# A change to a kernel

A Trainium2 kernel in Tile for eight cores. Each change is traced through the code before it is run; then its result is given, and at the end why.

## The inputs

From the reference program:

~~~python
D_MODEL = 1024
BATCH = 1
SEQ = 2048
DEPTH = 1
EXPAND = 2
D_MIX = EXPAND * D_MODEL
D_CONV = D_MIX // 2
D_LRU = D_MIX - D_CONV
N_CONV_HEADS = 8
N_LRU_HEADS = 16
LRU_HEAD_DIM = D_LRU // N_LRU_HEADS
SHORT_CONV_WIDTH = 3
LRU_CONV_WIDTH = 4
RG_LRU_C = 8.0
RMS_EPS = 1e-6
IN_COLS = 4 * D_CONV + 2 * D_LRU
kernel_name = "hymba_shortconv_rglru_hybrid"
_drawn_inputs = setup_float32
def setup_float32(seed: int = 0) -> dict:
    key = jax.random.key(0)
    ks = jax.random.split(key, 16)
    f32 = jnp.float32
    x = jax.random.normal(ks[0], (BATCH, SEQ, D_MODEL), f32)
    ln_g = 1.0 + 0.02 * jax.random.normal(ks[1], (D_MODEL,), f32)
    w_in = jax.random.normal(ks[2], (D_MODEL, IN_COLS), f32) * D_MODEL ** -0.5
    conv_w = jax.random.normal(ks[3], (SHORT_CONV_WIDTH, D_CONV), f32) * SHORT_CONV_WIDTH ** -0.5
    lru_conv_w = jax.random.normal(ks[4], (LRU_CONV_WIDTH, D_LRU), f32) * LRU_CONV_WIDTH ** -0.5
    lru_conv_b = 0.02 * jax.random.normal(ks[5], (D_LRU,), f32)
    w_a = jax.random.normal(ks[6], (N_LRU_HEADS, LRU_HEAD_DIM, LRU_HEAD_DIM), f32) * LRU_HEAD_DIM ** -0.5
    b_a = 0.02 * jax.random.normal(ks[7], (D_LRU,), f32)
    w_i = jax.random.normal(ks[8], (N_LRU_HEADS, LRU_HEAD_DIM, LRU_HEAD_DIM), f32) * LRU_HEAD_DIM ** -0.5
    b_i = 0.02 * jax.random.normal(ks[9], (D_LRU,), f32)
    a_init = jax.random.uniform(ks[10], (D_LRU,), f32, minval=0.9, maxval=0.999)
    lam = jnp.log(a_init) - jnp.log1p(-a_init)
    conv_out_g = 1.0 + 0.02 * jax.random.normal(ks[11], (D_CONV,), f32)
    lru_out_g = 1.0 + 0.02 * jax.random.normal(ks[12], (D_LRU,), f32)
    w_out = jax.random.normal(ks[13], (D_MIX, D_MODEL), f32) * D_MIX ** -0.5
    final_g = 1.0 + 0.02 * jax.random.normal(ks[14], (D_MODEL,), f32)
    return {"x": x, "ln_g": ln_g, "w_in": w_in, "conv_w": conv_w,
            "lru_conv_w": lru_conv_w, "lru_conv_b": lru_conv_b,
            "w_a": w_a, "b_a": b_a, "w_i": w_i, "b_i": b_i, "lam": lam,
            "conv_out_g": conv_out_g, "lru_out_g": lru_out_g,
            "w_out": w_out, "final_g": final_g}
def setup_float32(seed=0):
    import zlib
    import numpy as np
    out = dict(_drawn_inputs(seed))
    spreads = {}
    factors = {'ln_g': 2.87,
     'b_a': 8.0,
     'b_i': 8.0,
     'conv_out_g': 32.34,
     'lru_out_g': 32.691,
     'final_g': 8.26,
     'lru_conv_b': 3.058}
    for name, (base, spread) in spreads.items():
        noise = np.random.default_rng([zlib.crc32(name.encode()), seed]).standard_normal(out[name].shape)
        drawn = base * np.exp(spread * noise) if base else spread * noise
        out[name] = __import__('jax').numpy.asarray(drawn.astype(out[name].dtype))
    for name, factor in factors.items():
        out[name] = (out[name] * factor).astype(out[name].dtype)
    return out
def setup_inputs():
    return {k: jnp.asarray(v).astype(jnp.bfloat16) for k, v in setup_float32(0).items()}
~~~

## The kernel

This version passes the check below.

~~~python
from contextlib import ExitStack
import ml_dtypes
import numpy as np
import concourse.bass as bass
from concourse import mybir
from concourse.masks import make_identity
from concourse.libnrt import PhysicalAddress, get_dma_mask_from_physical, logical_to_physical_core_id
ACT = mybir.ActivationFunctionType
ALU = mybir.AluOpType
AX = mybir.AxisListType
BF = mybir.dt.bfloat16
F32 = mybir.dt.float32
NLE = "natural_log_exp_and_others"
SILU = "silu_and_others"
ALL8 = [list(range(8))]
def input_shard_spec():
    return {"x": (None, ("core_a", "core_b", "hbm"), None)}
def constants():
    ca = np.zeros((128, 384), np.float32)
    ca[:, :128] = np.eye(128)
    ca[:, 128:256] = 1.0 / 128
    for h in range(2):
        ca[h * 64:h * 64 + 64, 256 + h * 64:320 + h * 64] = 1.0 / 64
    ct = np.zeros((8, 32), np.float32)
    for r in range(8):
        for i in range(8):
            ct[r, i] = 1.0 if (0 < i < r) else 0.0
            ct[r, 8 + i] = 0.0 if (i < r or i == 0) else 1.0
            ct[r, 16 + i] = 1.0 if i < r else 0.0
            ct[r, 24 + i] = 1.0 if i == r - 1 else 0.0
    return ca.astype(ml_dtypes.bfloat16), ct
def kernel(tc, ins, outs):
    nc = tc.nc
    pe, dve, act, pl, sp = nc.tensor, nc.vector, nc.scalar, nc.gpsimd, nc.sync
    ca, ct = constants()
    ca_d = nc.inline_tensor(ca, name="const_a")
    ct_d = nc.inline_tensor(ct, name="const_t")
    x2 = ins["x"].rearrange("b s d -> (b s) d")
    out2 = outs[0].rearrange("b s d -> (b s) d")
    w_in, w_out = ins["w_in"], ins["w_out"]
    with ExitStack() as st:
        E = mybir.EngineType
        st.enter_context(tc.manual_schedule(engines={E.PE, E.Activation, E.Pool, E.SP}))
        P = st.enter_context(tc.sbuf_pool(name="P", bufs=1))
        R = st.enter_context(tc.sbuf_pool(name="R", bufs=2))
        PS = st.enter_context(tc.psum_pool(name="PS", bufs=6))
        PG = st.enter_context(tc.psum_pool(name="PG", bufs=2))
        def T(name, shape, dt=BF, tag=None):
            return P.tile(shape, dt, name=name, tag=tag or name)
        def psum(name, dt=F32, n=512):
            return PS.tile([128, n], dt, name=name, tag="ps")
        def psg(name):
            return PG.tile([128, 512], F32, name=name, tag="pg")
        xt = [T(f"x{i}", [128, 1024]) for i in range(2)]
        cat = T("cat", [128, 384])
        lgr = T("lgr", [8, 128])
        rows = T("rows", [104, 128])
        sp.dma_start(out=xt[0][:], in_=x2[0:128, :])
        act.dma_start(out=lgr[:], in_=ins["ln_g"].rearrange("(j p) -> j p", p=128))
        sp.dma_start(out=xt[1][:], in_=x2[128:256, :])
        make_identity(nc, cat[:, 0:128])
        off = {}
        r0 = 0
        for nm, n in (("lam", 8), ("lru_conv_w", 32), ("lru_conv_b", 8), ("b_a", 8), ("b_i", 8), ("conv_w", 24),
                      ("conv_out_g", 8), ("lru_out_g", 8)):
            src = ins[nm]
            src = src.rearrange("k (j p) -> (k j) p", p=128) if len(src.shape) == 2 else src.rearrange("(j p) -> j p", p=128)
            pl.dma_start(out=rows[r0:r0 + n, :], in_=src)
            off[nm] = r0
            r0 += n
        wgc = T("wgc", [128, 4, 8, 256], tag="big0")
        wxl = T("wxl", [128, 4, 8, 256], tag="big1")
        wgl = T("wgl", [128, 4, 8, 256])
        wc1 = T("wc1", [128, 2, 8, 512])
        wcv = [[T(f"wc{q}{i}", [128, 8, 512]) for i in range(2)] if q != 1 else [wc1[:, 0], wc1[:, 1]] for q in range(3)]
        loads = []
        def after(ins, other):
            tc.add_manual_dep(ins.ins, other.ins.name,
                              mybir.DependencyInfo(mybir.DependencyClass.Sync, mybir.DependencyReason.DATA))
        def big_load(out, in_, depth=3):
            ins = sp.dma_start(out=out, in_=in_)
            if len(loads) >= depth:
                after(ins, loads[-depth])
            loads.append(ins)
        def wload(t, col, n, depth=3):
            big_load(t, w_in[:, col:col + n].rearrange("(k p) c -> p k c", p=128), depth)
        for k in (0, 4):
            big_load(wgc[:, 0, k:k + 4], w_in[k * 128:k * 128 + 512, 3072:3328].rearrange("(k p) c -> p k c", p=128))
        for p in range(1, 4):
            wload(wgc[:, p], 3072 + 256 * p, 256)
        pid = sp.partition_id()
        tab = T("tab", [128, 32], F32)
        wload(wxl[:, 0], 4096, 256)
        sp.dma_start(out=tab[:], in_=ct_d[bass.ds(pid, 1), :].squeeze(0).partition_broadcast(128))
        wag = T("wag", [128, 8, 128])
        wig = T("wig", [128, 8, 128])
        zz = T("zz", [128, 512], tag="m1")
        dve.memset(zz[:], 0.0)
        dve.memset(wag[:].bitcast(mybir.dt.uint32), 0)
        dve.memset(wig[:].bitcast(mybir.dt.uint32), 0)
        wload(wxl[:, 1], 4096 + 256, 256, 2)
        for s in range(2):
            for w, t in (("w_a", wag), ("w_i", wig)):
                sp.dma_start(out=t[s * 64:(s + 1) * 64, :, s * 64:(s + 1) * 64],
                             in_=ins[w].rearrange("(j s) d e -> s d j e", s=2)[s])
        for p in range(2, 4):
            wload(wgl[:, p - 2], 5120 + 256 * (p - 2), 256)
            wload(wxl[:, p], 4096 + 256 * p, 256)
        wload(wgl[:, 2], 5120 + 256 * 2, 256)
        wload(wgl[:, 3], 5120 + 256 * 3, 256)
        for i in range(2):
            for q, col in ((1, 1024), (2, 2048), (0, 0)):
                for c in range(2):
                    wload(wcv[q][i][:, :, 256 * c:256 * c + 256], col + 512 * i + 256 * c, 256)
        woa = T("woa", [128, 2, 4, 1024], tag="big0")
        wo = [woa[:, 0], woa[:, 1]] + [T(f"wo{i}", [128, 4, 1024])[:] for i in (2, 3)]
        def wo_load(i):
            for c in range(2):
                r = i * 512 + c * 256
                big_load(wo[i][:, 2 * c:2 * c + 2, :], w_out[r:r + 256, :].rearrange("(k p) d -> p k d", p=128))
        sp.dma_start(out=cat[:, 128:384], in_=ca_d[:, 128:384])
        wo_load(0)
        wo_load(1)
        ident = cat[:, 0:128]
        act.preload_act_table_set(NLE)
        epst = T("epst", [128, 2], F32)
        dve.memset(epst[:, 0:1], 1e-6)
        dve.memset(epst[:, 1:2], 1e-18)
        warm = psg("warm")
        head = st.enter_context(ExitStack())
        head.enter_context(tc.manual_schedule(engines={E.DVE}))
        xT = T("xT", [128, 8, 260])
        xg = T("xg", [128, 8, 256], tag="sq")
        ss = T("ss", [128, 8], F32)
        scr = T("scr", [128, 1024])
        lng = T("lng", [128, 8], F32)
        ones = T("ones", [128, 128])
        dve.memset(ones[:], 1.0)
        dia = T("dia", [128, 2, 2, 128], tag="mu1")
        rbc = T("rbc", [128, 256], F32, tag="y_t")
        def ln_stats(i):
            act.activation(scr[:, 0:512], xt[i][:, 0:512], ACT.Square, scale=1.0 / 32, accum_out=ss[:, 4 * i:4 * i + 1])
            dve.scalar_tensor_tensor(scr[:, 512:1024], xt[i][:, 512:1024], 1.0 / 1024, xt[i][:, 512:1024],
                                     ALU.mult, ALU.mult, accum_out=ss[:, 4 * i + 1:4 * i + 2])
        def ln_eps(i):
            dve.tensor_scalar(ss[:, 4 * i + 1:4 * i + 2], ss[:, 4 * i + 1:4 * i + 2], 1e-6, None, ALU.add)
        def ln_rs(i):
            act.activation(ss[:, 4 * i + 2:4 * i + 3], ss[:, 4 * i:4 * i + 1], ACT.Ln, bias=ss[:, 4 * i + 1:4 * i + 2])
            act.activation(ss[:, 4 * i + 3:4 * i + 4], ss[:, 4 * i + 2:4 * i + 3], ACT.Exp, scale=-0.5)
        def ln_dia(i):
            rs = ss[:, 4 * i + 3:4 * i + 4]
            dve.tensor_scalar(dia[:, i, 0], ident, rs, None, ALU.mult)
            dve.scalar_tensor_tensor(dia[:, i, 1], ident, rs, dia[:, i, 0], ALU.mult, ALU.subtract)
        tps = {}
        def transpose(i):
            tps[i] = [PS.tile([128, 8, 128], BF, name="tp", tag="ps") for _ in range(2)]
            for k in range(8):
                pe.transpose(tps[i][k // 5][:, k, :], xt[i][:, k * 128:(k + 1) * 128], ident)
        def evac(i):
            lo = i * 128
            for k0, k1 in ((0, 3), (3, 5)):
                dve.tensor_tensor(xg[:, k0:k1, lo:lo + 128], tps[i][0][:, k0:k1],
                                  lng[:, k0:k1].unsqueeze(2).to_broadcast([128, k1 - k0, 128]), ALU.mult)
            for k in (5, 6, 7):
                act.activation(xg[:, k, lo:lo + 128], tps[i][1][:, k, :], ACT.Copy, scale=lng[:, k:k + 1])
        def warm_up(n):
            for _ in range(n):
                pe.matmul(warm[:], lhsT=zz[:, 0:128], rhs=zz[:], start=True, stop=True)
        warm_up(5)
        pl0 = psg("pl0")
        pl0b = pl0[:].bitcast(BF)
        pe.transpose(pl0b[:, 0:8], lgr[:], ident[0:8, 0:8])
        dve.tensor_copy(lng[:], pl0b[:, 0:8])
        ln_stats(0)
        transpose(0)
        ln_eps(0)
        evac(0)
        transpose(1)
        warm_up(2)
        evac(1)
        ln_rs(0)
        ln_stats(1)
        ln_eps(1)
        ln_rs(1)
        ln_dia(0)
        ln_dia(1)
        sgc = T("sgc", [128, 8, 256])
        gps = {}
        def g_silu(p, sg):
            act.activation(sg[:, 2 * p:2 * p + 2, :], gps[p][:].rearrange("p (t s) -> p t s", t=2), ACT.Silu)
        def g_mm(w, p, x, ks=range(8), ts=(0, 1)):
            for t in ts:
                for k in ks:
                    pe.matmul(gps[p, t], lhsT=w[:, p, k, t * 128:(t + 1) * 128], rhs=x[:, k], start=(k == 0),
                              stop=(k == 7))
        def g_psum(p):
            gps[p] = psum("gps")
            for t in range(2):
                gps[p, t] = gps[p][:, t * 256:(t + 1) * 256]
        g_psum(0)
        gps["b"] = psum("gpb")
        gps[0, 1] = gps["b"][:, 0:256]
        g_mm(wgc, 0, xg, range(4))
        g_mm(wgc, 0, xg, range(4, 8))
        g_psum(1)
        g_mm(wgc, 1, xg, ts=(0,))
        rbp = psg("rbp")
        for i in range(2):
            for h in range(2):
                pe.matmul(rbp[:, i * 128:(i + 1) * 128], lhsT=ones[:], rhs=dia[:, i, h], start=(h == 0), stop=(h == 1))
        dve.tensor_copy(rbc[:], rbp[:, 0:256])
        hx = T("hx", [128, 8, 4])
        dve.tensor_tensor(hx[:], xg[:, :, 252:256], rbc[:, 252:256].unsqueeze(1).to_broadcast([128, 8, 4]), ALU.mult)
        xn = xT[:, :, 4:260]
        def norm_x(eng, k):
            eng.tensor_tensor(xn[:, k:k + 2], xg[:, k:k + 2], rbc[:].unsqueeze(1).to_broadcast([128, 2, 256]), ALU.mult)
        evh = T("evh", [128, 8, 32])
        with tc.collective(replica_groups=ALL8, shared_outs=[evh[:]], sems=1) as cc:
            inc = cc.remote_dma_broadcast_einops(evh[:], hx[:].rearrange("p k f -> p (k f)"), remote_sem=cc.sems[0],
                                                 repeat="R p f -> S p R f")
            norm_x(pl, 6)
            cc.wait_inc(cc.sems[0], inc, acquire=[evh[:]])
        gpre = [T(f"gpre{p}", [128, 2, 256], F32, tag=f"xn{p}") for p in range(2)]
        pp = psg("pp")
        ppb = pp[:].bitcast(BF)
        pe.transpose(ppb[:, 0:104], rows[:], ident[0:104, 0:104])
        g_mm(wgc, 1, xg, ts=(1,))
        prm = T("prm", [128, 104], F32)
        def pcol(nm, idx):
            return prm[:, off[nm] + idx:off[nm] + idx + 1]
        lam = prm[:, off["lam"]:off["lam"] + 8]
        ls = T("ls", [128, 8, 8], F32)
        L = lambda i: ls[:, i, :]
        s4 = T("s4", [128, 8], F32)
        hba = T("hba", [128, 16], F32)
        norm_x(dve, 0)
        norm_x(dve, 2)
        act.copy(prm[:], ppb[:, 0:104])
        dve.tensor_scalar(L(7), lam, -1.0, None, ALU.mult)
        dve.tensor_tensor(L(0), lam, L(7), ALU.max)
        act.activation(L(1), L(0), ACT.Exp, scale=-1.0)
        norm_x(dve, 4)
        dve.tensor_scalar(L(2), L(1), 1.0, None, ALU.add)
        act.activation(L(3), L(2), ACT.Ln)
        act.preload_act_table_set(SILU)
        for t in range(2):
            dve.tensor_tensor(gpre[0][:, t], gps[0, t], rbc[:], ALU.mult)
        dve.tensor_tensor(gpre[1][:], gps[1][:].rearrange("p (t s) -> p t s", t=2),
                          rbc[:].unsqueeze(1).to_broadcast([128, 2, 256]), ALU.mult)
        dve.tensor_scalar(L(4), L(2), -1.0, None, ALU.add)
        dve.tensor_tensor(L(4), L(1), L(4), ALU.subtract)
        dve.reciprocal(L(5), L(2))
        dve.tensor_tensor(L(4), L(4), L(5), ALU.mult)
        dve.tensor_scalar(L(7), L(7), 0.0, None, ALU.max)
        dve.tensor_tensor(L(4), L(4), L(7), ALU.add)
        dve.tensor_tensor(L(3), L(3), L(4), ALU.add)
        dve.tensor_scalar(s4[:], L(3), -4.0, None, ALU.mult)
        dve.tensor_scalar(hba[:], prm[:, off["b_a"]:off["b_a"] + 16], 0.5, None, ALU.mult)
        for p in range(2):
            act.activation(sgc[:, 2 * p:2 * p + 2, :], gpre[p][:], ACT.Silu)
        for p in range(2, 4):
            g_psum(p)
            g_mm(wgc, p, xn)
            g_silu(p, sgc)
        for j in range(8):
            pl.tensor_scalar(sgc[:, j, :], sgc[:, j, :], pcol("conv_out_g", j), 0.0, ALU.mult, ALU.add)
        htmp = T("htmp", [128, 32, 8])
        dve.tensor_tensor(htmp[:], evh[:].rearrange("p r f -> p f r"),
                          tab[:, 24:32].unsqueeze(1).to_broadcast([128, 32, 8]), ALU.mult)
        with nc.allow_low_precision("one nonzero term"):
            dve.tensor_reduce(xT[:, :, 0:4], htmp[:].rearrange("p (k f) r -> p k f r", f=4), AX.X, ALU.add)
        head.close()
        la = T("la", [128, 8, 256], F32)
        t2 = T("t2", [128, 8, 256], F32)
        iu = T("iu", [128, 8, 256])
        rsum = T("rsum", [128, 8], F32)
        pxs, ubs = {}, {}
        def pe_x(j):
            pxs[j] = psum("px")
            for k in range(8):
                pe.matmul(pxs[j][:, 0:260], lhsT=wxl[:, j // 2, k, (j % 2) * 128:(j % 2 + 1) * 128], rhs=xT[:, k, :],
                          start=(k == 0), stop=(k == 7))
        def u_taps(j):
            px = pxs[j]
            u32 = R.tile([128, 256], F32, name="u32", bufs=3)
            act.activation(u32[:], px[:, 1:257], ACT.Identity, scale=pcol("lru_conv_w", j), bias=pcol("lru_conv_b", j))
            for k in (1, 2):
                dve.scalar_tensor_tensor(u32[:], px[:, 1 + k:257 + k], pcol("lru_conv_w", k * 8 + j), u32[:], ALU.mult, ALU.add)
            ubs[j] = R.tile([128, 256], BF, name="ub", bufs=3)
            dve.scalar_tensor_tensor(ubs[j][:], px[:, 4:260], pcol("lru_conv_w", 24 + j), u32[:], ALU.mult, ALU.add)
        def gates(j):
            pg = psg("pg")
            pe.matmul(pg[:, 0:256], lhsT=wag[:, j, :], rhs=ubs[j][:], start=True, stop=True)
            pe.matmul(pg[:, 256:512], lhsT=wig[:, j, :], rhs=ubs[j][:], start=True, stop=True)
            rt = R.tile([128, 256], F32, name="rt")
            act.activation(rt[:], pg[:, 0:256], ACT.Tanh, scale=0.5, bias=hba[:, j:j + 1], accum_out=rsum[:, j:j + 1])
            it = R.tile([128, 256], BF, name="it")
            act.activation(it[:], pg[:, 256:512], ACT.Tanh, scale=0.5, bias=hba[:, 8 + j:9 + j])
            pl.tensor_scalar(la[:, j, :], rt[:], s4[:, j:j + 1], s4[:, j:j + 1], ALU.mult, ALU.add)
            if j % 2 == 0:
                i1 = R.tile([128, 256], F32, name="i1", bufs=1)
                pl.tensor_scalar(i1[:], it[:], 1.0, 1.0, ALU.mult, ALU.add)
                pl.tensor_tensor(iu[:, j, :], i1[:], ubs[j][:], ALU.mult)
            else:
                dve.scalar_tensor_tensor(iu[:, j, :], it[:], 1.0, ubs[j][:], ALU.add, ALU.mult)
        cs = T("cs", [128, 8, 260])
        y_t = T("y_t", [128, 8, 256])
        sqc = T("sqc", [128, 8, 256], tag="sq")
        cvs, cxs, cxp = {}, {}, {}
        def proj(q, h, out, lo, n):
            for k in range(8):
                pe.matmul(out, lhsT=wcv[q][h // 4][:, k, (h % 4) * 128:(h % 4 + 1) * 128], rhs=xT[:, k, lo:lo + n],
                          start=(k == 0), stop=(k == 7))
        pcs = {}
        def pe_c(h):
            pcs[h] = psum("pc")
            proj(1, h, pcs[h][:, 0:260], 0, 260)
        def conv_c(h):
            pe_c(h)
            act.copy(cs[:, h, :], pcs[h][:, 0:260])
        def conv_x(h):
            px = psum("pxc")
            proj(2, h, px[:, 0:260], 0, 260)
            cxs[h] = R.tile([128, 260], BF, name="cx", bufs=5)
            cxp[h] = px
        def conv_cx(h):
            px = cxp[h]
            dve.tensor_tensor(cxs[h][:], cs[:, h, :], px[:, 0:260], ALU.mult)
        def taps(h, on_pool, part=2):
            if h % 2 == 0 and part != 1:
                cvs[h // 2] = R.tile([128, 2, 256], F32, name="cv", bufs=3)
            cv = cvs[h // 2][:, h % 2, :]
            cx = cxs[h]
            w = [pcol("conv_w", 8 * k + h) for k in range(3)]
            if on_pool:
                tmp = R.tile([128, 256], F32, name="ctmp", bufs=1)
                pl.tensor_scalar(cv, cx[:, 2:258], w[0], 0.0, ALU.mult, ALU.add)
                for k in (1, 2):
                    pl.tensor_scalar(tmp[:], cx[:, 2 + k:258 + k], w[k], 0.0, ALU.mult, ALU.add)
                    pl.tensor_tensor(cv, cv, tmp[:], ALU.add)
            else:
                if part != 1:
                    act.activation(cv, cx[:, 2:258], ACT.Copy, scale=w[0])
                for k in (1, 2) if part else ():
                    dve.scalar_tensor_tensor(cv, cx[:, 2 + k:258 + k], w[k], cv, ALU.mult, ALU.add)
        def conv_b(i):
            pb = psum("pb")
            for t in range(2):
                proj(0, 2 * i + t, pb[:, t * 256:(t + 1) * 256], 4, 256)
            return pb
        def conv_y(i, pb):
            s = slice(2 * i, 2 * i + 2)
            dve.tensor_tensor(y_t[:, s, :], cvs[i][:], pb[:].rearrange("p (t s) -> p t s", t=2), ALU.mult)
        def conv_sq(i):
            s = slice(2 * i, 2 * i + 2)
            act.activation(sqc[:, s, :], y_t[:, s, :], ACT.Square)
        sgl = T("sgl", [128, 8, 256])
        def g_unit(n):
            p, t = divmod(n, 2)
            if t == 0:
                g_psum(p)
            g_mm(wgl, p, xn, ts=(t,))
            if t == 1:
                g_silu(p, sgl)
                for j in (2 * p, 2 * p + 1):
                    pl.tensor_scalar(sgl[:, j, :], sgl[:, j, :], pcol("lru_out_g", j), 0.0, ALU.mult, ALU.add)
        pe_x(0)
        pe_x(1)
        u_taps(0)
        units = {1: (0,), 2: (1,), 3: (2,), 4: (3,), 5: (4,), 6: (5, 6), 7: (7,)}
        for j in range(8):
            if j < 6:
                pe_x(j + 2)
            if j < 7:
                u_taps(j + 1)
            for n in units.get(j, ()):
                g_unit(n)
            if j == 7:
                pe_c(0)
            gates(j)
            if j == 4:
                act.activation(t2[:, 0:4, :], la[:, 0:4, :], ACT.Tanh, scale=-1.0)
            if j == 6:
                act.activation(t2[:, 4:6, :], la[:, 4:6, :], ACT.Tanh, scale=-1.0)
        st.enter_context(tc.manual_schedule(engines={E.DVE}))
        act.activation(t2[:, 6:8, :], la[:, 6:8, :], ACT.Tanh, scale=-1.0)
        carry = T("carry", [128, 16], F32)
        at = T("at", [128, 8], F32)
        m1 = {}
        mu = {}
        G = [slice(0, 4), slice(4, 8)]
        act.preload_act_table_set(NLE)
        def decay_a(g):
            act.activation(la[:, G[g], :], la[:, G[g], :], ACT.Exp)
        def decay_l(g):
            m1[g] = T("m1", [128, 4, 256], F32, tag=("m1", "sq")[g])
            act.activation(m1[g][:], t2[:, G[g], :], ACT.Ln, scale=0.5, bias=epst[:, 1:2])
            act.activation(t2[:, G[g], :], t2[:, G[g], :], ACT.Ln, bias=1.0)
        def decay_s(g):
            dve.tensor_tensor(m1[g][:], m1[g][:], t2[:, G[g], :], ALU.subtract)
        def decay_m(g):
            mu[g] = T("mu", [128, 4, 256], tag=("scr", "mu1")[g])
            act.activation(mu[g][:], m1[g][:], ACT.Exp, scale=0.5)
        def drive(g):
            dve.tensor_tensor(iu[:, G[g], :], mu[g][:], iu[:, G[g], :], ALU.mult)
        def scan1(j):
            dve.tensor_tensor_scan(t2[:, j, :], la[:, j, :], iu[:, j, :], 0.0, ALU.mult, ALU.add)
        def X(*hs):
            for h in hs:
                conv_x(h)
        def C(*hs):
            for h in hs:
                conv_c(h)
        def norm(i, sq, mat, z):
            sl = slice(2 * i, 2 * i + 2)
            ps = psg("pn")
            pe.matmul(ps[:], lhsT=mat, rhs=sq[:, sl, :].rearrange("p t s -> p (t s)"), start=True, stop=True)
            l1 = R.tile([128, 512], F32, name="l1", bufs=2)
            act.activation(l1[:], ps[:], ACT.Ln, bias=epst[:, 0:1])
            r1 = R.tile([128, 512], BF, name="r1", bufs=4)
            act.activation(r1[:], l1[:], ACT.Exp, scale=-0.5)
            return lambda: dve.tensor_tensor(z[:, sl, :], z[:, sl, :], r1[:].rearrange("p (t s) -> p t s", t=2), ALU.mult)
        def lru_norm(i):
            return norm(i, sql, cat[:, 256:384], sgl)
        def conv_norm(i):
            return norm(i, sqc, cat[:, 128:256], sgc)
        def gate_y(eng, i):
            sl = slice(2 * i, 2 * i + 2)
            eng.tensor_tensor(sgc[:, sl, :], sgc[:, sl, :], y_t[:, sl, :], ALU.mult)
        def CX(h):
            if h:
                pe_c(h)
            conv_x(h)
        def cs_copy(eng, h):
            (eng.tensor_copy if eng is dve else eng.copy)(cs[:, h, :], pcs[h][:, 0:260])
        decay_l(0)
        dve.scalar_tensor_tensor(at[:], rsum[:], 256.0, s4[:], ALU.add, ALU.mult)
        CX(0)
        cs_copy(dve, 0)
        conv_cx(0)
        taps(0, True)
        CX(1)
        cs_copy(dve, 1)
        conv_cx(1)
        taps(1, True)
        decay_l(1)
        decay_s(0)
        CX(2)
        cs_copy(dve, 2)
        conv_cx(2)
        taps(2, True)
        decay_s(1)
        decay_m(0)
        decay_a(0)
        drive(0)
        decay_m(1)
        CX(3)
        cs_copy(dve, 3)
        conv_cx(3)
        taps(3, True)
        scan1(0)
        scan1(1)
        decay_a(1)
        act.activation(carry[:, 0:8], at[:], ACT.Exp)
        scan1(2)
        scan1(3)
        drive(1)
        CX(4)
        cs_copy(act, 4)
        conv_cx(4)
        scan1(4)
        scan1(5)
        pb0 = conv_b(0)
        CX(5)
        cs_copy(act, 5)
        pb1 = conv_b(1)
        scan1(6)
        scan1(7)
        carry_done = dve.tensor_copy(carry[:, 8:16], t2[:, :, 255:256].rearrange("p j o -> p (j o)"))
        conv_y(0, pb0)
        conv_sq(0)
        conv_cx(5)
        conv_y(1, pb1)
        conv_sq(1)
        every = T("every", [128, 8, 16], F32)
        with tc.collective(replica_groups=ALL8, shared_outs=[every[:]], sems=1) as cc:
            taps(4, True)
            inc = cc.remote_dma_broadcast_einops(every[:], carry[:], remote_sem=cc.sems[0], repeat="R p f -> S p R f")
            gate_y(pl, 0)
            cc.wait_inc(cc.sems[0], inc, acquire=[every[:]])
        taps(5, True)
        gate_y(pl, 1)
        del loads[:]
        loads += [carry_done] * 3
        wo_load(2)
        wo_load(3)
        fg = T("fg", [128, 1024], tag="wgl")
        sp.dma_start(out=fg[:], in_=ins["final_g"][:].partition_broadcast(128))
        CX(6)
        cs_copy(act, 6)
        z0 = conv_norm(0)
        conv_cx(6)
        CX(7)
        cs_copy(act, 7)
        taps(6, False, 0)
        z1 = conv_norm(1)
        cA = T("cA", [128, 8, 8], F32)
        cH = T("cH", [128, 8, 8], F32)
        cS = T("cS", [128, 8, 8], F32)
        ev = every[:].rearrange("p r (w j) -> p w j r", w=2)
        def tb(c):
            return tab[:, c:c + 8].unsqueeze(1).to_broadcast([128, 8, 8])
        def fl(t):
            return t[:].rearrange("p j r -> p (j r)")
        def combine():
            dve.tensor_tensor(cA[:], ev[:, 0], tb(0), ALU.mult)
            dve.tensor_tensor(cA[:], cA[:], tb(8), ALU.add)
            dve.tensor_tensor(cH[:], ev[:, 1], tb(16), ALU.mult)
            dve.tensor_tensor_scan(fl(cS), fl(cA), fl(cH), 0.0, ALU.mult, ALU.add)
        hb = T("hb", [128, 8, 256], tag="t2")
        zc, zl = sgc, sgl
        sql = T("sql", [128, 8, 256], tag="m1")
        def scan2(j):
            dve.tensor_tensor_scan(hb[:, j, :], la[:, j, :], iu[:, j, :], cS[:, j, 7:8], ALU.mult, ALU.add)
        def sq_h(i):
            sl = slice(2 * i, 2 * i + 2)
            act.activation(sql[:, sl, :], hb[:, sl, :], ACT.Square)
        def gate_h(eng, i):
            sl = slice(2 * i, 2 * i + 2)
            eng.tensor_tensor(sgl[:, sl, :], sgl[:, sl, :], hb[:, sl, :], ALU.mult)
        combine()
        pb2 = conv_b(2)
        scan2(0)
        scan2(1)
        gate_h(pl, 0)
        conv_cx(7)
        taps(7, False, 0)
        sq_h(0)
        taps(6, False, 1)
        z0()
        taps(7, False, 1)
        l0 = lru_norm(0)
        conv_y(2, pb2)
        conv_sq(2)
        gate_y(pl, 2)
        pb3 = conv_b(3)
        z2 = conv_norm(2)
        z1()
        scan2(2)
        scan2(3)
        gate_h(pl, 1)
        conv_y(3, pb3)
        conv_sq(3)
        sq_h(1)
        gate_y(pl, 3)
        scan2(4)
        z2()
        scan2(5)
        scr = T("scr2", [128, 1024], tag="scr")
        ot = [T(f"ot{i}", [128, 1024], tag=f"xn{i}") for i in range(2)]
        fs = T("fs", [128, 8], F32)
        po = {}
        def po_first(i, d):
            po[i, d] = psum("po")
            if i == 1:
                pe.matmul(po[i, d][:], lhsT=ident, rhs=xt[i][:, d * 512:(d + 1) * 512], start=True, stop=False)
        def po_mm(i, d, z, half, ks):
            for k in ks:
                pe.matmul(po[i, d][:], lhsT=z[:, k, i * 128:(i + 1) * 128],
                          rhs=wo[half * 2 + k // 4][:, k % 4, d * 512:(d + 1) * 512],
                          start=(i == 0 and half == 0 and k == 0), stop=(half == 1 and k == 7))
        hres = T("hres", [128, 2, 512], F32, tag="sq")
        def fin_sq(i, d):
            sl = slice(d * 512, (d + 1) * 512)
            h = po[i, d][:]
            if i == 0:
                dve.tensor_tensor(hres[:, d, :], po[i, d][:], xt[i][:, sl], ALU.add)
                h = hres[:, d, :]
            act.activation(scr[:, sl], h, ACT.Square, scale=1.0 / 32, accum_out=fs[:, 4 * i + d:4 * i + d + 1])
            return h
        def fin_out(i, hs):
            b = 4 * i
            act.activation(fs[:, b + 2:b + 3], fs[:, b + 1:b + 2], ACT.Ln, bias=fs[:, b:b + 1])
            act.activation(fs[:, b + 3:b + 4], fs[:, b + 2:b + 3], ACT.Exp, scale=-0.5)
            act.activation(scr[:, 0:512], hs[0], ACT.Copy, scale=fs[:, b + 3:b + 4])
            dve.scalar_tensor_tensor(ot[i][:, 512:1024], hs[1], fs[:, b + 3:b + 4], fg[:, 512:1024], ALU.mult, ALU.mult)
            dve.tensor_tensor(ot[i][:, 0:512], scr[:, 0:512], fg[:, 0:512], ALU.mult)
        def fin_eps(i):
            dve.tensor_scalar(fs[:, 4 * i:4 * i + 1], fs[:, 4 * i:4 * i + 1], 1e-6, None, ALU.add)
        def last(i):
            hs = []
            for d in range(2):
                po_mm(i, d, zl, 1, range(8))
                hs.append(fin_sq(i, d))
                if d == 0:
                    fin_eps(i)
            fin_out(i, hs)
        for d in range(2):
            po_first(0, d)
            po_mm(0, d, zc, 0, range(4))
        z3 = conv_norm(3)
        gate_h(pl, 2)
        scan2(6)
        scan2(7)
        po_first(1, 0)
        po_mm(1, 0, zc, 0, range(4))
        l1 = lru_norm(1)
        sq_h(2)
        z3()
        dve.tensor_tensor(sql[:, 6:8, :], hb[:, 6:8, :], hb[:, 6:8, :], ALU.mult)
        gate_h(dve, 3)
        l0()
        l1()
        for d in range(2):
            po_mm(0, d, zc, 0, (4, 5))
        lru_norm(2)()
        po_mm(1, 0, zc, 0, (4, 5))
        for d in range(2):
            po_mm(0, d, zc, 0, (6, 7))
        lru_norm(3)()
        for ks in (range(6), (6, 7)):
            for d in range(2):
                po_mm(0, d, zl, 1, ks)
                if ks[0]:
                    hs = [] if d == 0 else hs
                    hs.append(fin_sq(0, d))
        fin_eps(0)
        fin_out(0, hs)
        po_mm(1, 0, zc, 0, (6, 7))
        po_first(1, 1)
        po_mm(1, 1, zc, 0, range(8))
        last(1)
        fin = [T(f"fin{i}", [128, 8, 1024], tag=("big1", "wc1")[i]) for i in range(2)]
        groups = [(i, (r,)) for i in range(2) for r in (1, 2, 4, 5, 6, 3, 7)]
        def sem_of(i, r):
            return [n for n, (gi, rs) in enumerate(groups) if gi == i and r in rs][0]
        with tc.collective(replica_groups=ALL8, shared_outs=[fin[0][:], fin[1][:]], sems=len(groups)) as cc:
            for arm in tc.SwitchCoreId([mybir.EngineType.Pool], n=128):
                rank = arm.logical % 8
                root = logical_to_physical_core_id(arm.logical - rank, arm.node_id_4, trn_type="TRN2")
                mask = get_dma_mask_from_physical(arm.pa.phys, root)
                dst = PhysicalAddress.from_phys(root, node_id=arm.node_id_4)
                for i in range(2):
                    if rank != 0:
                        cc.remote_dma(fin[i][:, rank, :], ot[i][:], remote_sem=cc.sems[sem_of(i, rank)], pid=dst.pnc,
                                      routing_id=dst.rid, dma_engine_mask=mask)
                if rank == 0:
                    cc.wait_entry_barrier(synchronizes=[fin[0][:], fin[1][:]])
                    for i, rs in groups:
                        cc.wait_inc(cc.sems[sem_of(i, rs[0])], sum(16 if r < 4 else 8 for r in rs),
                                    acquire=[fin[i][:, r, :] for r in rs])
        o4 = out2.rearrange("(r i p) d -> i p r d", r=8, i=2)
        with tc.If(pid == 0):
            for i in range(2):
                for r in (0, 1, 2, 4, 5, 6, 3, 7):
                    sp.dma_start(out=o4[i][:, r], in_=fin[i][:, r, :] if r else ot[i][:])
~~~

## The check

Each version is built for the chip and then run in the instruction-level simulator with its race detector on. The run must end, and the outputs must be finite and agree with the reference within bounds. A version can fail by a data race, a semaphore race, a deadlock, NaN or inf, wrong values, a read of memory that it has not written, or a refusal by the build. The simulator fills memory that was never written with NaN and refuses most reads of bytes that still belong to an earlier tile. Tile gives a tile its slot at its first write; tiles of one tag take their slots in the order in which the code first writes them, while other ready work may be reordered; a deadlock over slots is found when the kernel is built.

## Change 1, to the kernel above

~~~diff
--- before.py
+++ after.py
@@ -221,10 +221,14 @@
             norm_x(pl, 6)
             cc.wait_inc(cc.sems[0], inc, acquire=[evh[:]])
         gpre = [T(f"gpre{p}", [128, 2, 256], F32, tag=f"xn{p}") for p in range(2)]
+        g_mm(wgc, 1, xg, ts=(1,))
         pp = psg("pp")
         ppb = pp[:].bitcast(BF)
         pe.transpose(ppb[:, 0:104], rows[:], ident[0:104, 0:104])
-        g_mm(wgc, 1, xg, ts=(1,))
+        g_psum(2)
+        g_mm(wgc, 2, xg)
+        g_psum(3)
+        g_mm(wgc, 3, xn)
         prm = T("prm", [128, 104], F32)
         def pcol(nm, idx):
             return prm[:, off[nm] + idx:off[nm] + idx + 1]
@@ -233,6 +237,15 @@
         L = lambda i: ls[:, i, :]
         s4 = T("s4", [128, 8], F32)
         hba = T("hba", [128, 16], F32)
+        gpre.append(T("gpre2", [128, 2, 256], F32, tag="mu1"))
+        def pre(p):
+            if p == 0:
+                for t in range(2):
+                    dve.tensor_tensor(gpre[0][:, t], gps[0, t], rbc[:], ALU.mult)
+            else:
+                dve.tensor_tensor(gpre[p][:], gps[p][:].rearrange("p (t s) -> p t s", t=2),
+                                  rbc[:].unsqueeze(1).to_broadcast([128, 2, 256]), ALU.mult)
+            act.activation(sgc[:, 2 * p:2 * p + 2, :], gpre[p][:], ACT.Silu)
         norm_x(dve, 0)
         norm_x(dve, 2)
         act.copy(prm[:], ppb[:, 0:104])
@@ -243,10 +256,15 @@
         dve.tensor_scalar(L(2), L(1), 1.0, None, ALU.add)
         act.activation(L(3), L(2), ACT.Ln)
         act.preload_act_table_set(SILU)
-        for t in range(2):
-            dve.tensor_tensor(gpre[0][:, t], gps[0, t], rbc[:], ALU.mult)
-        dve.tensor_tensor(gpre[1][:], gps[1][:].rearrange("p (t s) -> p t s", t=2),
-                          rbc[:].unsqueeze(1).to_broadcast([128, 2, 256]), ALU.mult)
+        pre(0)
+        pre(1)
+        htmp = T("htmp", [128, 32, 8])
+        dve.tensor_tensor(htmp[:], evh[:].rearrange("p r f -> p f r"),
+                          tab[:, 24:32].unsqueeze(1).to_broadcast([128, 32, 8]), ALU.mult)
+        with nc.allow_low_precision("one nonzero term"):
+            dve.tensor_reduce(xT[:, :, 0:4], htmp[:].rearrange("p (k f) r -> p k f r", f=4), AX.X, ALU.add)
+        pre(2)
+        g_silu(3, sgc)
         dve.tensor_scalar(L(4), L(2), -1.0, None, ALU.add)
         dve.tensor_tensor(L(4), L(1), L(4), ALU.subtract)
         dve.reciprocal(L(5), L(2))
@@ -256,19 +274,8 @@
         dve.tensor_tensor(L(3), L(3), L(4), ALU.add)
         dve.tensor_scalar(s4[:], L(3), -4.0, None, ALU.mult)
         dve.tensor_scalar(hba[:], prm[:, off["b_a"]:off["b_a"] + 16], 0.5, None, ALU.mult)
-        for p in range(2):
-            act.activation(sgc[:, 2 * p:2 * p + 2, :], gpre[p][:], ACT.Silu)
-        for p in range(2, 4):
-            g_psum(p)
-            g_mm(wgc, p, xn)
-            g_silu(p, sgc)
         for j in range(8):
             pl.tensor_scalar(sgc[:, j, :], sgc[:, j, :], pcol("conv_out_g", j), 0.0, ALU.mult, ALU.add)
-        htmp = T("htmp", [128, 32, 8])
-        dve.tensor_tensor(htmp[:], evh[:].rearrange("p r f -> p f r"),
-                          tab[:, 24:32].unsqueeze(1).to_broadcast([128, 32, 8]), ALU.mult)
-        with nc.allow_low_precision("one nonzero term"):
-            dve.tensor_reduce(xT[:, :, 0:4], htmp[:].rearrange("p (k f) r -> p k f r", f=4), AX.X, ALU.add)
         head.close()
         la = T("la", [128, 8, 256], F32)
         t2 = T("t2", [128, 8, 256], F32)
@@ -367,7 +374,7 @@
         pe_x(0)
         pe_x(1)
         u_taps(0)
-        units = {1: (0,), 2: (1,), 3: (2,), 4: (3,), 5: (4,), 6: (5, 6), 7: (7,)}
+        units = {j: (j,) for j in range(8)}
         for j in range(8):
             if j < 6:
                 pe_x(j + 2)
@@ -375,8 +382,10 @@
                 u_taps(j + 1)
             for n in units.get(j, ()):
                 g_unit(n)
+            if j == 6:
+                pe_c(0)
             if j == 7:
-                pe_c(0)
+                conv_x(0)
             gates(j)
             if j == 4:
                 act.activation(t2[:, 0:4, :], la[:, 0:4, :], ACT.Tanh, scale=-1.0)
@@ -430,7 +439,7 @@
         def CX(h):
             if h:
                 pe_c(h)
-            conv_x(h)
+                conv_x(h)
         def cs_copy(eng, h):
             (eng.tensor_copy if eng is dve else eng.copy)(cs[:, h, :], pcs[h][:, 0:260])
         decay_l(0)
@@ -539,97 +548,109 @@
         taps(6, False, 1)
         z0()
         taps(7, False, 1)
+        conv_y(2, pb2)
+        gate_y(pl, 2)
+        pb3 = psum("pb")
+        proj(0, 6, pb3[:, 0:256], 4, 256)
         l0 = lru_norm(0)
-        conv_y(2, pb2)
         conv_sq(2)
-        gate_y(pl, 2)
-        pb3 = conv_b(3)
-        z2 = conv_norm(2)
+        proj(0, 7, pb3[:, 256:512], 4, 256)
         z1()
         scan2(2)
         scan2(3)
         gate_h(pl, 1)
+        sq_h(1)
         conv_y(3, pb3)
-        conv_sq(3)
-        sq_h(1)
         gate_y(pl, 3)
         scan2(4)
-        z2()
-        scan2(5)
         scr = T("scr2", [128, 1024], tag="scr")
         ot = [T(f"ot{i}", [128, 1024], tag=f"xn{i}") for i in range(2)]
-        fs = T("fs", [128, 8], F32)
+        fs = T("fs", [128, 16], F32)
+        parts = {0: (0, 512), 1: (512, 512), 2: (512, 256), 3: (768, 256)}
         po = {}
         def po_first(i, d):
             po[i, d] = psum("po")
             if i == 1:
-                pe.matmul(po[i, d][:], lhsT=ident, rhs=xt[i][:, d * 512:(d + 1) * 512], start=True, stop=False)
+                lo, n = parts[d]
+                pe.matmul(po[i, d][:, 0:n], lhsT=ident, rhs=xt[i][:, lo:lo + n], start=True, stop=False)
         def po_mm(i, d, z, half, ks):
+            lo, n = parts[d]
             for k in ks:
-                pe.matmul(po[i, d][:], lhsT=z[:, k, i * 128:(i + 1) * 128],
-                          rhs=wo[half * 2 + k // 4][:, k % 4, d * 512:(d + 1) * 512],
+                pe.matmul(po[i, d][:, 0:n], lhsT=z[:, k, i * 128:(i + 1) * 128],
+                          rhs=wo[half * 2 + k // 4][:, k % 4, lo:lo + n],
                           start=(i == 0 and half == 0 and k == 0), stop=(half == 1 and k == 7))
         hres = T("hres", [128, 2, 512], F32, tag="sq")
         def fin_sq(i, d):
-            sl = slice(d * 512, (d + 1) * 512)
-            h = po[i, d][:]
+            lo, n = parts[d]
+            h = po[i, d][:, 0:n]
             if i == 0:
-                dve.tensor_tensor(hres[:, d, :], po[i, d][:], xt[i][:, sl], ALU.add)
+                dve.tensor_tensor(hres[:, d, :], h, xt[i][:, lo:lo + n], ALU.add)
                 h = hres[:, d, :]
-            act.activation(scr[:, sl], h, ACT.Square, scale=1.0 / 32, accum_out=fs[:, 4 * i + d:4 * i + d + 1])
+            c = 8 * i + d
+            act.activation(scr[:, lo:lo + n], h, ACT.Square, scale=1.0 / 32, accum_out=fs[:, c:c + 1])
             return h
-        def fin_out(i, hs):
-            b = 4 * i
-            act.activation(fs[:, b + 2:b + 3], fs[:, b + 1:b + 2], ACT.Ln, bias=fs[:, b:b + 1])
-            act.activation(fs[:, b + 3:b + 4], fs[:, b + 2:b + 3], ACT.Exp, scale=-0.5)
-            act.activation(scr[:, 0:512], hs[0], ACT.Copy, scale=fs[:, b + 3:b + 4])
-            dve.scalar_tensor_tensor(ot[i][:, 512:1024], hs[1], fs[:, b + 3:b + 4], fg[:, 512:1024], ALU.mult, ALU.mult)
-            dve.tensor_tensor(ot[i][:, 0:512], scr[:, 0:512], fg[:, 0:512], ALU.mult)
-        def fin_eps(i):
-            dve.tensor_scalar(fs[:, 4 * i:4 * i + 1], fs[:, 4 * i:4 * i + 1], 1e-6, None, ALU.add)
-        def last(i):
-            hs = []
-            for d in range(2):
-                po_mm(i, d, zl, 1, range(8))
-                hs.append(fin_sq(i, d))
-                if d == 0:
-                    fin_eps(i)
-            fin_out(i, hs)
+        def fin_pre(i, d, h, out):
+            lo, n = parts[d]
+            dve.tensor_tensor(out, h, fg[:, lo:lo + n], ALU.mult)
+        def fin_rs(i, d):
+            b = 8 * i
+            act.activation(fs[:, b + 4:b + 5], fs[:, b + d:b + d + 1], ACT.Ln, bias=fs[:, b:b + 1])
+            act.activation(fs[:, b + 5:b + 6], fs[:, b + 4:b + 5], ACT.Exp, scale=-0.5)
+            return fs[:, b + 5:b + 6]
         for d in range(2):
             po_first(0, d)
             po_mm(0, d, zc, 0, range(4))
+            if d == 0:
+                z2 = conv_norm(2)
+                conv_sq(3)
+                gate_h(pl, 2)
+        z2()
+        scan2(5)
+        po_first(1, 0)
+        po_mm(1, 0, zc, 0, range(4))
         z3 = conv_norm(3)
-        gate_h(pl, 2)
+        sq_h(2)
         scan2(6)
         scan2(7)
-        po_first(1, 0)
-        po_mm(1, 0, zc, 0, range(4))
-        l1 = lru_norm(1)
-        sq_h(2)
         z3()
         dve.tensor_tensor(sql[:, 6:8, :], hb[:, 6:8, :], hb[:, 6:8, :], ALU.mult)
         gate_h(dve, 3)
         l0()
-        l1()
         for d in range(2):
             po_mm(0, d, zc, 0, (4, 5))
-        lru_norm(2)()
+        lru_norm(1)()
         po_mm(1, 0, zc, 0, (4, 5))
         for d in range(2):
             po_mm(0, d, zc, 0, (6, 7))
+        lru_norm(2)()
+        po_mm(1, 0, zc, 0, (6, 7))
         lru_norm(3)()
-        for ks in (range(6), (6, 7)):
-            for d in range(2):
-                po_mm(0, d, zl, 1, ks)
-                if ks[0]:
-                    hs = [] if d == 0 else hs
-                    hs.append(fin_sq(0, d))
-        fin_eps(0)
-        fin_out(0, hs)
-        po_mm(1, 0, zc, 0, (6, 7))
-        po_first(1, 1)
-        po_mm(1, 1, zc, 0, range(8))
-        last(1)
+        pf = T("pf", [128, 1024], F32, tag="t2")
+        po_mm(0, 0, zl, 1, range(8))
+        h0 = fin_sq(0, 0)
+        dve.tensor_scalar(fs[:, 0:1], fs[:, 0:1], 1e-6, None, ALU.add)
+        fin_pre(0, 0, h0, h0)
+        po_mm(0, 1, zl, 1, range(8))
+        h1 = fin_sq(0, 1)
+        rs = fin_rs(0, 1)
+        act.activation(ot[0][:, 0:512], h0, ACT.Copy, scale=rs)
+        dve.scalar_tensor_tensor(ot[0][:, 512:1024], h1, rs, fg[:, 512:1024], ALU.mult, ALU.mult)
+        for d in (2, 3):
+            po_first(1, d)
+            po_mm(1, d, zc, 0, range(8))
+        po_mm(1, 0, zl, 1, range(8))
+        h0 = fin_sq(1, 0)
+        fin_pre(1, 0, h0, pf[:, 0:512])
+        po_mm(1, 2, zl, 1, range(8))
+        h2 = fin_sq(1, 2)
+        fin_pre(1, 2, h2, pf[:, 512:768])
+        dve.tensor_scalar(fs[:, 8:9], fs[:, 8:9], 1e-6, fs[:, 10:11], ALU.add, ALU.add)
+        po_mm(1, 3, zl, 1, range(8))
+        h3 = fin_sq(1, 3)
+        rs = fin_rs(1, 3)
+        act.activation(ot[1][:, 0:512], pf[:, 0:512], ACT.Copy, scale=rs)
+        dve.scalar_tensor_tensor(ot[1][:, 768:1024], h3, rs, fg[:, 768:1024], ALU.mult, ALU.mult)
+        dve.tensor_scalar(ot[1][:, 512:768], pf[:, 512:768], rs, None, ALU.mult)
         fin = [T(f"fin{i}", [128, 8, 1024], tag=("big1", "wc1")[i]) for i in range(2)]
         groups = [(i, (r,)) for i in range(2) for r in (1, 2, 4, 5, 6, 3, 7)]
         def sem_of(i, r):
~~~

### Trace

1. The hunks, in order.
 - Hunk 1: `g_mm(wgc, 1, xg, ts=(1,))` moves ahead of the `pp` transpose. `g_psum(2)`, `g_mm(wgc, 2, xg)`, `g_psum(3)` and `g_mm(wgc, 3, xn)` are added right after that transpose (tag "ps", tiles `xg` and `xT`).
 - Hunk 2: `gpre2` is added, tag "mu1", 2048 bytes per partition; helper `pre(p)` is added.
 - Hunk 3: `pre(0)`, `pre(1)`, the `htmp` block, `pre(2)` and `g_silu(3, sgc)` are placed after the SILU preload.
 - Hunk 4: the old Silu, `g_mm(wgc, p, xn)` and `htmp` lines go.
 - Hunks 5 to 7: `units` is one per trip; `pe_c(0)` moves to j == 6 and `conv_x(0)` to j == 7; `CX(0)` becomes empty.
 - Hunk 8: the tail is rearranged. `pb3` is filled in two halves, `fs` has 16 columns, `parts` splits row tile 1 into 512, 256 and 256, and `pf` takes tag "t2".

2. Hunk 1, operands of pair 2. `g_mm(wgc, 2, xg)` reads `xg[:, k]` for k = 0..7. `evac(0)` and `evac(1)` wrote k = 0..4 on DVE and 5..7 on ACT, columns 0..255. `xg` has no row normalisation, and `pre(2)` multiplies by `rbc` before Silu. The row factor depends on s alone, so it commutes with the contraction. This operand closes.

3. Hunk 1, operands of pair 3. `g_mm(wgc, 3, xn)` expands to `rhs=x[:, k]` with `xn = xT[:, :, 4:260]`, for t = 0, 1 and k = 0..7. Who has written those bytes by this point in the code? The only writer of `xn` is `norm_x`, two k per call:
 - `norm_x(pl, 6)`, inside the first collective block, writes k = 6, 7. It is before the matmuls.
 - `norm_x(dve, 0)` writes k = 0, 1; `norm_x(dve, 2)` writes k = 2, 3. Both come after `hba = T(...)` and after the new `def pre(p)`, so below the matmuls.
 - `norm_x(dve, 4)` writes k = 4, 5, below the `L(1)` Exp, lower still.
 So the first trip (t = 0, k = 0) reads `xT[:, 0, 4:260]` with no earlier write. Trip k = 3 and trip k = 5 are the same. Only k = 6, 7 are covered.

4. Can the later `norm_x` calls be seen as producers? Dependencies come from access history in the order the code is traced. For k = 0..5 the matmul is the earlier access and the DVE multiply the later, so the edge is write after read: DVE waits for PE. PE gets no wait on `norm_x(dve, ...)`. PE is also under `manual_schedule`, so its queue keeps the printed order. No schedule puts the DVE writes first.

5. Do those bytes hold anything valid? `xT` has its own tag with one buffer, and its first write is `norm_x(pl, 6)`, which gives it its slot but fills only k = 6, 7. The halo `tensor_reduce` writes columns 0..3 only, and later. Nothing earlier shares the tag. The bytes for k = 0..5 are therefore never written, and the simulator has NaN there. In the previous version the pair 3 matmuls stood below all three DVE calls, so the order was right; the move crossed them.

6. Consequence. The read at the very first pair 3 matmul is of unwritten SBUF. If it were let through, `gps[3]` would be NaN, and `g_silu(3, sgc)` would carry it to `sgc[:, 6:8]`. The fault at its source is the unwritten read.

7. Hunk 2, `gpre2` on "mu1". `dia` (1024 bytes) has that slot first and is last read by the `rbp` matmuls, which precede. `mu[1]` takes it later, after `pre(2)`'s Silu. First-write order is `dia`, `gpre2`, `mu[1]`, the code's order. `pre(2)` has one PSUM input and one SBUF input on DVE, which the PSUM page of the Trainium skill allows. No fault.

8. Hunk 3. `htmp` reads `evh` after `cc.wait_inc(..., acquire=[evh[:]])` and `tab` after its load. The tile was already in the head scope, so only its place moves. `g_silu(3, sgc)` would be right if `gps[3]` were. `prm` is written before `pcol` is used by Pool.

9. Hunks 5 to 7. At j == 7 `conv_x(0)` needs `wcv[2][0]` and one "ps" slot. The late order is `px(7)` at j = 5, `gps(3)` and `pc(0)` at j = 6, `pxc(0)` at j = 7: four live, six slots. `cs_copy(dve, 0)` and `conv_cx(0)` still follow. The unit list gives n = 0..7 once each, with `g_psum` on even n. It closes.

10. Hunk 8, `pb3`. `proj(0, 6)` fills columns 0:256 with its own start and stop, then `proj(0, 7)` starts in the same bank. By the Trainium skill's PSUM page a first matmul clears bits and not data, and group 6 is complete by then, so its sums stay.

11. Hunk 8, statistics and parts. For i = 0, columns 0 and 1 hold sums and 4, 5 the root. For i = 1, d = 0, 2, 3 give columns 8, 10, 11; `tensor_scalar` adds 1e-6 and column 10 to column 8; `fin_rs(1, 3)` takes Ln of column 11 with bias column 8, writing 12 and 13. Index 13 is below 16. Each part's eight `zc` and eight `zl` matmuls are counted: part (1, 0) gets 0..3, (4, 5), (6, 7), then `zl`.

12. Hunk 8, slots and order. `pf` on "t2" follows `hb`, whose last readers (`gate_h(dve, 3)`, the `sql[:, 6:8]` product) are earlier in the code. `hres` on "sq" follows `sqc`, last read by `conv_norm(3)`, also earlier. `conv_sq(3)` precedes `conv_norm(3)`, and `z2()` and `z3()` precede the `zc` k = 4..7 matmuls. No second fault appears.

13. Weighing. Step 3 is certain on every schedule and lies early: PE reads `xT` k = 0..5 before any write, and the tracer orders the writes after it. It is not a race, since step 4 gives the order, and not a deadlock, since DVE merely waits for PE. NaN is what the read would propagate, so E is the near alternative label. The forecast is a read of memory never written.

Verdict before the run: it reads memory that it has not written, or goes out of bounds (chance of passing: 3 in 100).

### Result

The version read memory that it had not written, or went out of bounds.

~~~text
concourse.bass_interp.WorkerFailure: Worker process crashed during simulation: 1 (exit code 1), 2 (exit code 1), 3 (exit code 1), 4 (exit code 1), 5 (exit code 1), 6 (exit code 1), 7 (exit code 1), 8 (exit code 1)
Worker 1 raised RuntimeError: Attempt to read data for sbuf tensor xT_190 (id: 27) accessed memory that's uninitialized
(The other workers' errors are in this exception's `raised`, and on stderr.)
~~~

## Trying a fix

Step 3 found it: `xT_190` in the message is `xT`, whose k = 0..5 pair 3 reads before `norm_x(dve, ...)`. The same slip stands in the tail: `gate_h(pl, 2)` reads `hb[:, 4:6]` before `scan2(5)` writes `hb[:, 5]`. Both readers move below their writers.

~~~diff
--- before.py
+++ after.py
@@ -228,6 +228,4 @@
         g_psum(2)
         g_mm(wgc, 2, xg)
-        g_psum(3)
-        g_mm(wgc, 3, xn)
         prm = T("prm", [128, 104], F32)
         def pcol(nm, idx):
@@ -254,4 +252,6 @@
         act.activation(L(1), L(0), ACT.Exp, scale=-1.0)
         norm_x(dve, 4)
+        g_psum(3)
+        g_mm(wgc, 3, xn)
         dve.tensor_scalar(L(2), L(1), 1.0, None, ALU.add)
         act.activation(L(3), L(2), ACT.Ln)
@@ -604,7 +604,7 @@
                 z2 = conv_norm(2)
                 conv_sq(3)
-                gate_h(pl, 2)
         z2()
         scan2(5)
+        gate_h(pl, 2)
         po_first(1, 0)
         po_mm(1, 0, zc, 0, range(4))
~~~

All eight k of `xn` are now written before pair 3 reads them, and both halves of `hb[:, 4:6]` before Pool's product. The PE order and the order of "ps" tiles stay as in the failing version, so no slot is added. Pool has nothing between the old and the new place of `gate_h(pl, 2)`. What remains is a fault in the rearranged tail that the early stop hid; its reads and slots recount cleanly. Chance of passing: 86 in 100.

The patched version passed the check.

The run confirms that both moved reads pass in the simulator; the patched version was not run on a chip. It cures the fault: pair 3 now waits for the `norm_x` writes, with no wait beyond the data. PE's queue keeps its order, so only the reads that came too early are given up. No run tested the `gate_h(pl, 2)` move alone, so its need rests on the code. The code shows no further place to mend.

## Why change 1 failed

The rule comes from the code and Tile's dependency tracking: a read is ordered only after writes printed before it. In the earlier passing kernel, pair 3's matmuls stood below all three DVE `norm_x` calls.

The second slip, seen in the code and not isolated by a run, falls under the same rule: `gate_h(pl, 2)` used to stand below `scan2(4)` and `scan2(5)`.

A chip would be harmed too: for k = 0..5, pair 3 would multiply whatever bytes `xT` held instead of normalised input (not run).

The trace in hindsight. Steps 3 to 5 decided it, and the run bears them out.

Step 12 is false: "No second fault appears". `gate_h(pl, 2)` reads `hb[:, 4:6]`, but the failing version prints it before `scan2(5)`, the writer of `hb[:, 5]`; only `scan2(4)` is above it. On tag "t2" index 5 of the 2-byte `hb` lies in the second half of the 4-byte `t2[:, 2]`, so the gate would take bytes not written under `hb`. This lies later than the reported stop, so it was not reached. The patched version does not have it.

Two counts of steps 9 and 11 hold: four late "ps" tiles against six, and column 13 below 16. The patched version keeps those parts, so the slot and `fs` doubts close in the simulator.

To carry over. When any reader is moved earlier, or a writer later, list each index that is read and find its printed write above the read: here k = 0..5 of `xT`, and index 5 of `hb` for a two-index slice.
